# A change to a kernel

A Trainium2 kernel in raw Bass. Each change is traced through the code before it is run; then its result is given, and at the end why.

## The inputs

From the reference program:

~~~python
D_MODEL = 2048
BATCH = 1
SEQ = 256
DEPTH = 2
DEC_BATCH = 1
DEC_SEQ = 32
PAST_LEN = 256
CHUNK = 64
N_MIXERS = 2
N_LRU_LAYERS = (DEPTH + 1) // 2
N_POOL_LAYERS = DEPTH // 2
D_RNN = D_MODEL
LRU_HEADS = 8
LRU_BLOCK = D_RNN // LRU_HEADS
CONV_WIDTH = 4
LRU_C = 8.0
POOL_WINDOWS = (2, 4, 8, 16)
POOL_GROUPS = 4
POOL_GROUP_DIM = D_MODEL // POOL_GROUPS
POOL_STATE = max(POOL_WINDOWS) - 1
MOE_GROUPS = 4
MOE_EXPERTS_PER_GROUP = 4
N_EXPERTS = MOE_GROUPS * MOE_EXPERTS_PER_GROUP
MOE_TOP_K = 2
D_EXPERT = 512
DEEPNORM_ALPHA = (2.0 * DEPTH) ** 0.25
DEEPNORM_BETA = (8.0 * DEPTH) ** -0.25
LN_EPS = 1e-5
kernel_name = "hawk_pool_hmoe_stream_step"
F32 = jnp.float32
~~~

The reference program's inputs, by name, type and shape:

~~~text
x_prompt: float32 [1, 256, 2048]
x_sample: float32 [1, 32, 2048]
state_lru_h: float32 [1, 1, 2048]
state_lru_conv: float32 [1, 1, 3, 2048]
state_pool: float32 [1, 1, 15, 2048]
lru_w_in: float32 [1, 2048, 4096]
lru_conv_w: float32 [1, 4, 2048]
lru_conv_b: float32 [1, 2048]
lru_w_a: float32 [1, 8, 256, 256]
lru_b_a: float32 [1, 8, 256]
lru_w_x: float32 [1, 8, 256, 256]
lru_b_x: float32 [1, 8, 256]
lru_lambda: float32 [1, 2048]
lru_w_out: float32 [1, 2048, 2048]
pool_w: float32 [1, 4, 512, 512]
pool_scale: float32 [1, 2048]
ln_g: float32 [2, 2, 2048]
ln_b: float32 [2, 2, 2048]
moe_router_g_w: float32 [2, 2048, 4]
moe_router_g_b: float32 [2, 4]
moe_router_e_w: float32 [2, 2048, 16]
moe_router_e_b: float32 [2, 16]
moe_w_gate_up: float32 [2, 16, 2048, 1024]
moe_w_down: float32 [2, 16, 512, 2048]
~~~

## The kernel

This version passes the check below. Parts that the changes do not touch are left out, as marked.

~~~python
import numpy as np
import concourse.bass as bass
from concourse import mybir
from contextlib import ExitStack
F32 = mybir.dt.float32
F32R = mybir.dt.float32r
I32 = mybir.dt.int32
ALU = mybir.AluOpType
ACT = mybir.ActivationFunctionType
AX = mybir.AxisListType
D = 2048
KD = D // 128
TP, TS = 256, 32
T = TP + TS
TILES = [(0, 128), (128, 128), (256, 32)]
# ... lines 16 to 20 left out
NG, NE = 4, 4
# ... lines 22 to 24 left out
ES = 64
# ... lines 26 to 33 left out
NSLOT, SLOT = 6, 4096
# ... lines 35 to 63 left out
ROW_BANK = (0, 1, 2, 3, 7, 5)
# ... lines 65 to 75 left out
TGP = TG + 1
# ... lines 77 to 90 left out
        self.eng, self.sem, self.n, self.i, self.per = eng, sem, 0, None, 0
# ... lines 92 to 102 left out
def encoder_step(nc, A, O):
    ctx = ExitStack()
    with ctx:
        def sb(name, shape, dt=F32):
            return ctx.enter_context(nc.sbuf_tensor(name, shape, dt))
        def sem(name):
            return ctx.enter_context(nc.semaphore(name))
        with nc.sbuf_tensor("ring_lo", [128, NSLOT, SLOT], F32R) as ring_lo:
            pass
        ring = sb("ring", [128, NSLOT, SLOT])
        xT = sb("xT", [128, KD, T])
        z = xT
        with nc.sbuf_tensor("ylo", [128, KD, T], F32R) as ylo:
            pass
        with nc.sbuf_tensor("gate_hi", [128, 3 * D], F32R) as gate_hi:
            pass
        xtok = sb("xtok", [128, 3, D])
        with nc.sbuf_tensor("uc_split", [128, 12 * TGP], F32R) as uc_split:
# ... lines 121 to 127 left out
        ident = sb("ident", [128, 128])
# ... lines 129 to 132 left out
        before = sb("before", [128, 128])
# ... lines 134 to 155 left out
        tstat = sb("tstat", [128, 3, 3])
        tvar, trstd, tnmr = [tstat[:, i, :] for i in range(3)]
# ... lines 158 to 177 left out
        src_now = sb("src_now", [128, 1], I32)
        dst_now = sb("dst_now", [128, 2], I32)
        gslot = sb("gslot", [128, NE])
        zstat = mean[:, 0:24].rearrange("p (a b) -> p a b", a=4)
        zmv = sb("zmv", [128, 2])
# ... lines 183 to 188 stand in the diff
            n = int(np.prod(shape))
            v = tensor[:, at:at + n]
            names = " ".join("abc"[:len(shape)])
            kw = {"abc"[i]: s for i, s in enumerate(shape[1:], 1)}
            return v.rearrange(f"p ({names}) -> p {names}", **kw) if len(shape) > 1 else v
# ... lines 194 to 200 stand in the diff
        xsel = carve(xsel_f, 0, KD, NE * ES)
        up = carve(work, 0, FE)
        act = carve(work, FE, 2, KF * W)
        sel = carve(work, 1280, NE, ES)
        spread_to = carve(work, 1536, NE, W)
        slot_iota = carve(work, 1920, WINS * W)
        slot_gate = carve(work, 2688, WINS * NE)
        slot_rank = carve(work, 2720, (WINS + 1) * NE)
        slot_tok = carve(work, 2756, WINS, 2)
        slot_f = carve(work, 2772, 2, WINS)
        members = carve(work, 2788, 3, NG + NG * NE)
# ... lines 212 to 217 stand in the diff
        pair = carve(arena, 3044, 3, 16)
        th = carve(arena, 0, FE)
        P = carve(arena, FE, 3, WINS * W)
        XS, ZS = xtok[0:W, 0, :], xtok[0:W, 1, :]
        prow = carve(sqm, 0, 3, 128)
        xTf = xT[:, :, :].rearrange("p k t -> p (k t)")
        ln_row = [xTf[0:W, i * D:(i + 1) * D] for i in range(2)]
        res_row = [ln_row, [arena[0:W, FE:FE + D], xtok[0:W, 2, :]]]
# ... lines 226 to 229 left out
        UC, GG, GS, TR, TX, AA = [carve(arena, i * 2 * TGP, 2, TGP)[:, :, 0:TG] for i in range(6)]
        UC_all = carve(arena, 0, 2, TGP)
        UC_lo, UC_hi = [carve(uc_split, i * 2 * TGP, 2, TGP) for i in (3, 5)]
        gates_hi = gate_hi[:, KD * T:KD * T + 1024]
        TL = carve(sqm, 0, 2, TG)
        sq_last = [sqm[:, 0:T], sqm[:, T:2 * T], uext[:, 0, 0:T], uext[:, 1, 0:T]]
        sq_of = {0: [arena[:, i * T:(i + 1) * T] for i in range(KD - 4)] + sq_last, 2: sq_last * (KD // 4)}
        xtf = xtok[:, :, :].rearrange("p i d -> p (i d)")
        yT = carve(xtf, 0, KD, T)
        spare = xtf[:, D:3 * D]
        PX = PW + TP + PW + TS
        pext, pa, pb = [carve(xsel_f, i * 4 * PX, 4, PX) for i in range(3)]
        pdiff = [carve(work, 0, 4, T), carve(arena, D, 4, T)]
# ... lines 243 to 253 left out
        vself = sem("vself")
        tr_full = {i: sem(f"tr_full{i}") for i in (0, 1, 2)}
        tr_act = {i: sem(f"tr_act{i}") for i in (0, 1, 2)}
# ... lines 257 to 268 left out
        z_ready = {i: sem(f"z_ready{i}") for i in (0, 2)}
# ... lines 270 to 278 left out
        two = range(2)
# ... lines 280 to 286 left out
        route_ready = [sem(f"route_ready{i}") for i in two]
        th_ready = [sem(f"th_ready{i}") for i in two]
        gated = [sem(f"gated{i}") for i in two]
        sel_ready = [sem(f"sel_ready{i}") for i in two]
        act_ready = [sem(f"act_ready{i}") for i in two]
        last_ready = [sem(f"last_ready{i}") for i in two]
        vmoe = [sem(f"vmoe{i}") for i in two]
        x_out = [sem(f"x_out{i}") for i in two]
# ... lines 295 to 298 left out
        src_ready = [sem(f"src_ready{i}") for i in two]
        dst_ready = [sem(f"dst_ready{i}") for i in two]
        rows_in = [sem(f"rows_in{i}") for i in two]
        rows_turned = [sem(f"rows_turned{i}") for i in two]
        xsel_even = [sem(f"xsel_even{i}") for i in two]
        xsel_odd = [sem(f"xsel_odd{i}") for i in two]
        act_turned = [sem(f"act_turned{i}") for i in two]
        kept = [sem(f"kept{i}") for i in two]
# ... lines 307 to 321 stand in the diff
        pool_diff = sem("pool_diff")
        out_st = sem("out_st")
        w_in = A["lru_w_in"][0].rearrange("(k p) e -> p k e", p=128)
        w_a = A["lru_w_a"].rearrange("l h i j -> (l h i j)")
        w_x = A["lru_w_x"].rearrange("l h i j -> (l h i j)")
        w_out = A["lru_w_out"][0].rearrange("(k p) e -> p k e", p=128)
        pool_w = A["pool_w"][0].rearrange("g (k p) j -> g p k j", p=128)
        x_rows = [nc.dram_tensor(f"x_rows{l}", (T, D), F32).ap() for l in two]
        n_rows = nc.dram_tensor("n_rows", (T, D), F32).ap()
        gu_w = [A["moe_w_gate_up"][l].rearrange("e d f -> (e d f)") for l in two]
        dn_w = [A["moe_w_down"][l].rearrange("e f d -> (e f d)") for l in two]
# ... lines 333 to 341 left out
        def _(eng):
            xp, xs = A["x_prompt"][0], A["x_sample"][0]
            for i, (t0, m) in enumerate(TILES):
                src = xp[t0:t0 + m, :] if t0 < TP else xs
                eng.dma_start(xtok[0:m, i, :], src).then_inc(x_in[i], 16)
            def rows(v, src):
                r0, q = (v % 8) * KD, v // 8
                eng.dma_start(prow[r0:r0 + src.shape[0], q, :], src).then_inc(prm_in, 16)
# ... lines 350 to 355 left out
            def router_offsets():
                for l in two:
                    eng.dma_start(brow[0:4, l:l + 1], A["moe_router_g_b"][l].rearrange("(j o) -> j o", o=1)).then_inc(brow_in, 16)
                    eng.dma_start(brow[4:20, l:l + 1], A["moe_router_e_b"][l].rearrange("(j o) -> j o", o=1)).then_inc(brow_in, 16)
            def affine_and_zero_rows():
                for l in two:
# ... lines 362 to 364 left out
                for t0, m in TILES:
                    eng.dma_start(n_rows[t0:t0 + m, :].rearrange("t (a c) -> t a c", c=256),
                                  place[0:m, 0:256].unsqueeze(1).to_broadcast([m, D // 256, 256])).then_inc(back_in, 16)
# ... lines 368 to 372 left out
            for h in range(HEADS):
                for j in range(3):
# ... lines 375 to 390 left out
                    else:
                        for a, w in enumerate((w_a, w_x)):
                            src = w[h * (256 * 256):(h + 1) * (256 * 256)].rearrange("(k p j) -> p k j", k=2, p=128)
# ... lines 394 to 409 left out
            def window_loads(l, group, seq, base, first=False):
# ... lines 411 to 413 left out
                for kind, e in WINDOW_ORDER:
                    for c in range(CHUNKS_OF[kind]):
                        w, per_expert = (gu_w[l], D * 2 * FE) if kind == "gu" else (dn_w[l], FE * D)
                        at = snap(group * (NE * per_expert) + (e * per_expert + c * 128 * SLOT))
                        src = w[bass.ds(at, 128 * SLOT)].rearrange("(p f) -> p f", p=128)
                        if first and p == NSLOT:
                            eng.wait_ge(rows_in[l], 16)
                            eng.dma_start(spare, src).then_inc(spare_in, 16)
# ... lines 422 to 432 left out
                        eng.dma_start(ring_at(n), src).then_inc(ring_ready[slot_of(n)], 16)
                        p += 1
            extra = 0
            for l, base in enumerate((C_MOE0, C_MOE1)):
# ... lines 437 to 454 left out
                if l == 0:
# ... lines 456 to 460 left out
                    for c, landed in ((slice(0, D // 2), back_in), (slice(D // 2, D), back_late)):
                        for dst, (t0, m) in zip((xtok[:, 0, c], xtok[:, 2, c], xtok[W:128, 1, c]), TILES):
                            eng.dma_start(dst, n_rows[t0:t0 + m, c]).then_inc(landed, 16)
        @block.gpsimd
        def _(eng):
            eng.memset(ident[:, :], 0.0).then_inc(consts, 1)
# ... lines 467 to 470 left out
            eng.affine_select(out=ident[:, :], in_=ident[:, :], compare_op=ALU.not_equal, fill=1.0, base=0,
# ... lines 472 to 477 left out
            def moe(l):
                def fetch(turn):
                    eng.wait_ge(x_out[l], 48)
                    eng.wait_ge(src_ready[l], turn)
                    eng.indirect_dma_start(xtok[:, 0, :], None, x_rows[l], bass.IndirectOffsetOnAxis(src_now[:, 0:1], 0),
                                           bounds_check=T - 1, oob_is_err=False).then_inc(rows_in[l], 16)
                def put(turn=None):
                    if turn is None:
                        eng.wait_ge(rows_last[l], 1)
                    else:
                        eng.wait_ge(x_out[l], 48)
# ... lines 489 to 494 left out
                    else:
                        eng.indirect_dma_start(O["y_prompt"][0], bass.IndirectOffsetOnAxis(dst_now[0:W, 0:1], 0), ZS, None,
                                               bounds_check=TP - 1, oob_is_err=False).then_inc(rows_out[l], 16)
                        eng.indirect_dma_start(O["y_sample"][0], bass.IndirectOffsetOnAxis(dst_now[0:W, 1:2], 0), ZS, None,
                                               bounds_check=TS - 1, oob_is_err=False).then_inc(rows_out[l], 16)
                def window(turn, first=False):
                    if not first:
                        put(turn)
# ... lines 503 to 508 stand in the diff
                eng.wait_ge(route_ready[l], 1)
                n_win = eng.value_load(route_i[0:1, l, 0:1], min_val=NG, max_val=NG + MORE)
                with eng.Fori(FLAT + 2, n_win + 2) as turn:
                    window(turn)
                if l == 1:
# ... lines 514 to 525 left out
        def _(eng):
            for l in two:
# ... lines 528 to 534 left out
            def rows(v, src):
                r0, q = (v % 8) * KD, v // 8
                eng.dma_start(prow[r0:r0 + src.shape[0], q, :], src).then_inc(prm_in, 16)
# ... lines 538 to 542 left out
            def turn_in(n):
                q, t0 = n % 4, TILES[n // 4][0]
                eng.wait_ge(tr_full[0], n + 1)
                eng.activation(xT[:, 4 * q:4 * q + 4, t0:t0 + 128],
                               ps[:, IN_BANK[n], :].rearrange("p (k c) -> p k c", k=4), ACT.Copy).then_inc(tr_act[0], 1)
# ... lines 548 to 557 stand in the diff
            def high_part(p):
                n, at = ((p // PARTS_HEAD) * 3 + (p % PARTS_HEAD) // PARTS_CHUNK if p < PARTS_LRU else
                         C_OUT + (p - PARTS_LRU) // PARTS_CHUNK), p % PARTS_CHUNK
                if n == 0:
                    eng.wait_ge(first_in[at], 16)
                elif at == 0:
                    eng.wait_ge(ring_ready[slot_of(n)], ready_at(n))
                eng.wait_ge(parts_used, p + 1)
                eng.activation(whi[:, p % NPART, :], ring_at(n)[:, at * PART:(at + 1) * PART], ACT.Copy)\
                   .then_inc(hi_ready, 1)
            def high_of_x(q):
                eng.activation(yhi[:, 4 * q:4 * q + 4, 0:TP], xT[:, 4 * q:4 * q + 4, 0:TP], ACT.Copy).then_inc(xs_hi, 1)
            eng.wait_ge(tr_act[0], 3)
# ... lines 571 to 573 left out
            eng.activation(xT[:, :, TP:T], ps[:, TAIL_BANK, :].rearrange("p (k c) -> p k c", k=KD), ACT.Copy)\
               .then_inc(tr_act[0], 1)
            eng.wait_ge(tr_act[0], 4)
            eng.activation(yhi[:, :, TP:T], xT[:, :, TP:T], ACT.Copy).then_inc(xs_tail_hi, 1)
# ... lines 578 to 581 left out
            eng.wait_ge(tr_act[0], 5)
# ... lines 583 to 587 left out
            for a in range(2):
                eng.wait_ge(init_tr, 1 + a)
                eng.activation(wrT[:, :, a * 10:a * 10 + 10, :].rearrange("p l j k -> p j l k"),
                               ps[:, 2 + a, 0:320].rearrange("p (j l k) -> p j l k", j=10, l=2), ACT.Copy).then_inc(init_cp, 1)
            eng.wait_ge(init_tr, 3)
            eng.activation(poolpre[:, :, :].rearrange("p r k -> p (r k)"), ps[:, 7, 0:KD * PW], ACT.Copy)\
               .then_inc(init_cp, 1)
            eng.wait_ge(init_tr, 4)
            eng.activation(prmT[:, 0:336], ps[:, 5, 0:336], ACT.Copy).then_inc(init_cp, 1)
            eng.wait_ge(derived, 1)
            eng.activation(sp[1][:, :], sp[0][:, :], ACT.Exp, scale=-1.0).then_inc(lam_exp, 1)
            def gelu_tanh(h):
                eng.wait_ge(gin_ready, h + 1)
                eng.activation(GG[:, :, 0:T], GS[:, :, 0:T], ACT.Tanh, scale=0.7978845608028654)\
                   .then_inc(gtanh_ready, 1)
            for h in range(HEADS):
# ... lines 604 to 607 left out
                for b in range(2):
                    eng.activation(uext[:, b, CW - 1:CW - 1 + TP], ps[:, b, 0:TP], ACT.Copy)
                    eng.activation(uext[:, b, TP + 2 * (CW - 1):UX], ps[:, b, TP:T], ACT.Copy)\
                       .then_inc(u_copied, 1)
                for p in range(8, 12):
                    high_part(h * PARTS_HEAD + p)
                    if p == 8:
# ... lines 615 to 617 left out
                        eng.activation(gates_hi, ring_at(n)[:, 0:1024], ACT.Copy).then_inc(gates_hi_ready, 1)
                    if p == 9:
                        eng.wait_ge(uc_ready, h + 1)
                        eng.activation(UC_hi[:, :, :], UC_all[:, :, :], ACT.Copy).then_inc(uc_hi_ready, 1)
# ... lines 622 to 627 left out
                for b in range(2):
                    blk = h * 2 + b
                    eng.activation(TR[:, b, :], ps[:, 4 + b, 0:TG], ACT.Tanh, scale=0.5,
                                   bias=half_ba[:, bass.ds(blk, 1)])
                    last = eng.activation(TX[:, b, :], ps[:, 6 + b, 0:TG], ACT.Tanh, scale=0.5,
                                          bias=half_bx[:, bass.ds(blk, 1)])
                last.then_inc(ri_read, 1)
                eng.wait_ge(ri_read, h + 2)
                for b in range(2):
                    blk = h * 2 + b
                    c = c_lam[:, bass.ds(blk, 1)]
                    eng.activation(AA[:, b, :], TR[:, b, :], ACT.Exp, scale=c, bias=c)
                    last = eng.activation(TL[:, b, :], TR[:, b, :], ACT.Tanh, scale=c, bias=c)
# ... lines 641 to 644 left out
                eng.activation(TL[:, :, :], TL[:, :, :], ACT.Sqrt, scale=-1.0, bias=tiny[:, 0:1])\
                   .then_inc(mult_ready, 1)
            eng.wait_ge(head_done, HEADS + 1)
            eng.activation(yhi[:, 14:KD, :], yT[:, 14:KD, :], ACT.Copy).then_inc(yhi_ready, 1)
            def squares(n, blocks):
                for k in blocks:
                    eng.wait_ge(z_ready[n], k + 1)
# ... lines 652 to 659 left out
            def layer_norm(n):
                squares(n, range(12, KD))
                eng.wait_ge(stat_done[n], 1)
                eng.activation(msq[:, 0:T], ps[:, 6, 0:T], ACT.Copy).then_inc(sums_copied, 1)
                eng.wait_ge(var_ready[n], 1)
                eng.activation(trstd, tvar, ACT.Sqrt).then_inc(std_ready[n], 1)
            def moe(l):
                if l == 0:
                    eng.wait_ge(brow_in, 128)
# ... lines 669 to 677 stand in the diff
                eng.wait_ge(ex_in, 2 * l + 1)
                eng.activation(r4[1][:, :, :], r4[0][:, :, :], ACT.Exp).then_inc(ex_out, 1)
                eng.wait_ge(ex_in, 2 * l + 2)
                eng.activation(r1[3][:, :, :], r1[2][:, :, :], ACT.Exp).then_inc(ex_out, 1)
                if l == 0:
                    eng.wait_ge(cstT_full, 1)
                    eng.activation(cstT[:, :], ps[:, 6, 128:256], ACT.Copy).then_inc(cstT_ready, 1)
# ... lines 685 to 689 left out
                eng.wait_ge(x_out[l], 48)
                eng.wait_ge(rows_in[l], 16)
                if l == 0:
                    for dst, name in zip(res_row[0], ("ln_g", "ln_b")):
                        eng.dma_start(dst, A[name][0, 0:1, :].to_broadcast([W, D])).then_inc(ln_row_in, 16)
                if l == 1:
                    for i, name in enumerate(("ln_g", "ln_b")):
                        eng.dma_start(ln_row[i], A[name][1, 1:2, :].to_broadcast([W, D])).then_inc(ln_row_in, 16)
                base = C_MOE0 if l == 0 else C_MOE1
                def even_rows(w, q):
                    eng.wait_ge(rows_turned[l], w * PAIRS + (q + 1))
                    for b in range(2):
                        k = 2 * q + b
                        last = eng.activation(xsel[:, k, :], ps[:, 6, b * 256:(b + 1) * 256], ACT.Identity,
                                              scale=affine_of[:, l, 0, k:k + 1], bias=affine_of[:, l, 1, k:k + 1])
                    last.then_inc(xsel_even[l], 1)
                def take_last(used):
                    for r, c in enumerate(LAST_OF_BANK):
                        eng.wait_ge(parts_used, used - BANK_LEFT[r])
                        last = eng.activation(last_block[c * QB:(c + 1) * QB, :], ps[3 * QB:4 * QB, 2 + r, :], ACT.Copy)
# ... lines 710 to 713 left out
                def normalise(done, done_sem):
                    if l == 0:
                        eng.wait_ge(znorm_ready[l], done)
                        eng.activation(ZS, ZS, ACT.Identity, scale=zr[0:W, :], bias=zn[0:W, :]).then_inc(done_sem, 1)
                def window(w, first=False, own=False, ahead=False):
# ... lines 719 to 732 left out
                    eng.activation(spread_to[0:ES, :, :], ps[0:ES, 7, 0:NE * W].rearrange("p (e s) -> p e s", e=NE),
                                   ACT.Copy).then_inc(act_ready[l], 1)
                    for e in range(NE):
                        eng.wait_ge(parts_used, seq * PARTS_WIN + (parts0 + GU_END[e]))
                        eng.activation(th[0:ES, :], ps[0:ES, e % 2, :], ACT.Tanh, scale=0.5)
                        eng.activation(up[0:ES, :], ps[ES:2 * ES, e % 2, :], ACT.Copy).then_inc(th_ready[l], 1)
# ... lines 739 to 742 left out
                        eng.activation(act[:, e % 2, :], ps[:, 6 + e % 2, 0:KF * W], ACT.Copy).then_inc(act_ready[l], 1)
                        if e == 0 and first:
                            eng.wait_ge(places_done, l + 1)
                            eng.activation(places_raw, ps[:, 5, RAW_AT:RAW_AT + WINS * W // 4], ACT.Copy).then_inc(places_out, 1)
                        if e == 0 and first and l == 1:
                            eng.wait_ge(slots_full, 3 * l + 3)
                            eng.dma_start(res_row[1][0], A["ln_g"][1, 0:1, :].to_broadcast([W, D])).then_inc(ln_row_in, 16)
                            eng.wait_ge(parts_used, seq * PARTS_WIN + (parts0 + (NSLOT + 1) * PARTS_CHUNK))
                            eng.dma_start(res_row[1][1], A["ln_b"][1, 0:1, :].to_broadcast([W, D])).then_inc(ln_row_in, 16)
# ... lines 752 to 765 left out
                if l == 0:
                    act_extra.append(eng.snap(n_win - NG))
                    eng.wait_ge(znorm_ready[0], n_win)
                    for q in range(2):
                        c = slice(q * 512, (q + 1) * 512)
                        eng.activation(ZS[:, c], ZS[:, c], ACT.Identity, scale=zr[0:W, :], bias=zn[0:W, :])\
                           .then_inc(rows_last[0], 1)
                    for k in range(0, KD, 2):
                        eng.wait_ge(back_turned, k + 1)
                        g, b = (V_LNG + 1) * KD + k, (V_LNB + 1) * KD + k
                        eng.activation(xT[:, k, :], ps[:, BACK_BANK[k % 8], 0:T], ACT.Identity, scale=prmT[:, g:g + 1],
                                       bias=prmT[:, b:b + 1]).then_inc(x_ready[1], 1)
# ... lines 778 to 780 left out
            for q in range(4):
                eng.wait_ge(pst_full, q + 1)
                eng.activation(prow_out[:, q * 512:(q + 1) * 512], ps[0:PT, 4, :], ACT.Copy)\
# ... lines 784 to 788 left out
            eng.dma_start(O["pool_sample"][0, 0], prow_out[TS:PT, :]).then_inc(out_st, 16)
# ... lines 790 to 794 left out
        def _(eng):
            mm = nc.tensor.matmul
            eng.wait_ge(consts, 9)
            def turn_in(n):
                i, q = n // 4, n % 4
                for b in range(4):
                    k = 4 * q + b
                    last = nc.tensor.transpose(ps[:, IN_BANK[n], b * 128:(b + 1) * 128],
# ... lines 803 to 818 stand in the diff
                    nc.tensor.transpose(ps[:, 3, 0:128], ident[:, :], ident[:, :])
            stay_warm(14)
            eng.wait_ge(x_in[0], 16)
            for n in range(4):
                turn_in(n)
# ... lines 824 to 827 left out
            eng.wait_ge(tr_act[0], 1)
# ... lines 829 to 832 left out
            eng.wait_ge(tr_act[0], 2)
            for k in range(KD):
                last = nc.tensor.transpose(ps[:, TAIL_BANK, k * TS:(k + 1) * TS], xtok[0:TS, 2, k * 128:(k + 1) * 128],
                                           ident[0:TS, 0:TS])
            last.then_inc(tr_full[0], 1)
            eng.wait_ge(wr_in, 64)
            for a in range(2):
                for j in range(a * 10, a * 10 + 10):
                    src = wg_row[:, :, j] if j < 4 else we_row[:, :, j - 4]
                    last = nc.tensor.transpose(ps[:, 2 + a, (j % 10) * 32:(j % 10 + 1) * 32], src, ident[0:32, 0:32])
# ... lines 843 to 845 left out
            for a in range(2):
                last = nc.tensor.transpose(ps[:, 7, a * 120:(a + 1) * 120], pstrow[:, a, :], ident[0:120, 0:120])
# ... lines 848 to 850 left out
            for q in range(3):
                r = 128 if q < 2 else 80
                last = nc.tensor.transpose(ps[:, 5, q * 128:q * 128 + r], prow[0:r, q, :], ident[0:r, 0:r])
            last.then_inc(init_tr, 1)
            for h in range(HEADS):
                for j in range(2):
# ... lines 857 to 863 left out
                    for q in range(PARTS_CHUNK):
# ... lines 865 to 870 left out
                        for k in range(4 * q, 4 * q + 4):
                            for b in range(2):
# ... lines 873 to 875 left out
                                mm(o, hi, yhi[:, k, :], start=(k == 0), stop=False)
# ... lines 877 to 904 left out
            def sum_blocks(n, r):
# ... lines 906 to 913 left out
                elif n == 2:
# ... lines 915 to 917 left out
                for j in range(4):
                    at = (n // 2) * 20 * KD + 4 * r + j
                    last = mm(ps[32 * j:32 * (j + 1), 5, 0:T], wr_all[:, at:at + 31 * KD + 1:KD], z[:, 4 * r + j, :],
# ... lines 921 to 923 left out
            def total(n):
                eng.wait_ge(sums_copied, n + 2)
                for a, partial in enumerate((mean, msq)):
                    for i in range(3):
                        last = mm(ps[:, 7, 3 * a + i:3 * a + i + 1], partial[:, i * 128:(i + 1) * 128], ones[:, 0:1],
                                  start=True, stop=True)
                last.then_inc(stat_done[n], 1)
            for i in range(N_OUT):
                n = C_OUT + i
                if i >= 2:
                    eng.wait_ge(z_ready[0], 2 * (i - 1))
                if i == 1:
                    eng.wait_ge(router_ready, 1)
                    for l in two:
                        for a in range(2):
                            last = mm(ps[:, 5, 32 + (2 * l + a) * 20:32 + (2 * l + a + 1) * 20],
                                      scol[:, l, a:a + 1].to_broadcast([20, 128]), ident[0:20, 0:20], start=True, stop=True)
# ... lines 941 to 943 left out
                for q in range(PARTS_CHUNK):
# ... lines 945 to 948 left out
                    for k in range(4 * q, 4 * q + 4):
# ... lines 950 to 952 left out
                        for b in range(2):
# ... lines 954 to 956 left out
                            mm(o, hi, yhi[:, k, :], start=(k == 0), stop=False)
                            mm(o, hi, ylo[:, k, :], start=False, stop=False)
                            last = mm(o, lo, yhi[:, k, :], start=False, stop=(k == KD - 1))
                    last.then_inc(parts_used, 1)
            def stay_awake(n):
                for _ in range(n):
                    mm(ps[:, 2, 0:T], ones[:, :], prmT[:, 0:T], start=True, stop=True)
            def moe(l):
                eng.wait_ge(lgT_ready, l + 1)
                for i, (t0, m) in enumerate(TILES):
                    last = mm(ps[0:m, 6, i * 32:i * 32 + 20], lgT[:, t0:t0 + m], fold[:, :], start=True, stop=True)
                last.then_inc(lg_done, 1)
                rows_of_x(1 + l)
                eng.wait_ge(oh_ready, 2 * l + 1)
                m = NG + NG * NE
                mm(ps[:, 4, 0:3 * m], before[:, :], members[:, :, :].rearrange("p i m -> p (i m)"), start=True, stop=False,
                   skip_group_check=True)
                mm(ps[:, 4, m:3 * m], ones[:, :], members[:, 0:2, :].rearrange("p i m -> p (i m)"), start=False, stop=False,
                   skip_group_check=True)
                mm(ps[:, 4, 2 * m:3 * m], ones[:, :], members[:, 0, :], start=False, stop=True, skip_group_check=True)\
                    .then_inc(cnt_done, 1)
                if l == 0:
                    eng.wait_ge(cst_done, 1)
                    nc.tensor.transpose(ps[:, 6, 128:256], cst[:, :, :].rearrange("p b j -> p (b j)"), ident[:, :])\
                        .then_inc(cstT_full, 1)
                base = C_MOE0 if l == 0 else C_MOE1
                def slots(at, m, c0):
                    for i in range(3):
                        last = mm(ps[0:W, 5, at:at + m], P[:, i, 0:W], vals[:, i, c0:c0 + m], start=(i == 0), stop=(i == 2))
                    last.then_inc(slots_full, 1)
                def places_of_all():
                    for i in range(3):
                        for c in range(4):
                            last = mm(ps[c * QB:(c + 1) * QB, 5, RAW_AT:RAW_AT + WINS * W // 4], vals[:, i, :],
# ... lines 991 to 993 left out
                def turn_places():
                    for h in range(WINS // 4):
                        last = nc.tensor.transpose(ps[0:W, 5, 64 + h * 128:64 + (h + 1) * 128],
                                                   places_raw[:, h * W:(h + 1) * W], ident[:, :])
                    last.then_inc(slots_full, 1)
                def select_rows(w, q):
# ... lines 1000 to 1002 left out
                    if q >= 2:
                        eng.wait_ge(xsel_odd[l] if q % 2 else xsel_even[l], w * (PAIRS // 2) + (q // 2))
                    for b in range(2):
                        k = 2 * q + b
                        last = mm(ps[:, 6 + q % 2, b * 256:(b + 1) * 256], XS.rearrange("s (c p j) -> s c j p", c=4, j=4)[:, k // 4, k % 4, :],
# ... lines 1008 to 1016 stand in the diff
                def window(w, first=False, own=False, ahead=False):
                    seq = w if l == 0 else w + pe_extra[0]
                    def turn_spread():
                        for e in range(NE):
                            last = nc.tensor.transpose(ps[0:ES, 7, e * W:(e + 1) * W], sel[0:W, e, :], ident[0:W, 0:W])
                        last.then_inc(act_turned[l], 1)
                    def turn_act(e):
                        eng.wait_ge(gated[l], w * NE + (e + 1))
                        eng.wait_ge(act_ready[l], w * (NE + 1) + 1)
                        for f in range(KF):
                            last = mm(ps[:, 6 + e % 2, f * W:(f + 1) * W], th[0:ES, :].rearrange("s (c p j) -> s c j p", c=2, j=2)[:, f // 2, f % 2, :],
                                      spread_to[0:ES, e, :], start=True, stop=True)
                        last.then_inc(act_turned[l], 1)
                    for i, (kind, e, q) in enumerate(WINDOW_PARTS):
# ... lines 1031 to 1036 left out
                        if first and i == OVER_AT:
                            eng.wait_ge(oh_ready, 2 * l + 2)
                            over = r4[4]
                            mm(ps[:, 4, 0:3 * NG], before[:, :], over[:, :, :].rearrange("p i g -> p (i g)"), start=True,
                               stop=False, skip_group_check=True)
                            mm(ps[:, 4, NG:3 * NG], ones[:, :], over[:, 0:2, :].rearrange("p i g -> p (i g)"), start=False,
                               stop=False, skip_group_check=True)
                            mm(ps[:, 4, 2 * NG:4 * NG], ones[:, :], over[:, 0:1, :].to_broadcast([128, 2, NG]), start=False,
                               stop=False, skip_group_check=True)
                            for j in (1, 2):
                                last = mm(ps[:, 4, 3 * NG:4 * NG], ones[:, :], over[:, j, :], start=False, stop=(j == 2),
# ... lines 1048 to 1144 left out
            for g in range(NG):
# ... lines 1146 to 1155 left out
                for b in range(4):
                    if g >= 1:
                        eng.wait_ge(z_ready[2], 4 * (g - 1) + b + 1)
# ... lines 1159 to 1168 left out
        def _(eng):
# ... lines 1170 to 1214 left out
            for n in (1, 3, 5, 7):
                q, t0 = n % 4, TILES[n // 4][0]
# ... lines 1217 to 1281 left out
            for h in range(HEADS):
# ... lines 1283 to 1346 left out
                STT(yT[:, bass.ds(h * 2, 2), 0:TP], GG[:, :, 0:TP], 0.5, TR[:, :, 0:TP], ALU.mult, ALU.mult)
                STT(yT[:, bass.ds(h * 2, 2), TP:T], GG[:, :, TP:T], 0.5, TR[:, :, TG - TS:TG], ALU.mult, ALU.mult)\
                    .then_inc(head_done, 1)
                lk.check()
            def out_add(i):
                eng.wait_ge(parts_used, NPART + PARTS_LRU + (i + 1) * PARTS_CHUNK)
                for b in range(2):
                    k = 2 * i + b
                    STT(z[:, k, :], xT[:, k, :], ALPHA, ps[:, k % 4, 0:T], ALU.mult, ALU.add).then_inc(z_ready[0], 1)
# ... lines 1356 to 1363 left out
            for part in range(NPART, PARTS_OUT):
# ... lines 1365 to 1367 left out
                if part == NPART + 1:
                    keep_state(HEADS - 1)
                    for l in two:
                        gain = prmT[:, (V_LNG + 2 * l) * KD:(V_LNG + 2 * l + 1) * KD]
                        ins = TT_(wrT[:, l, :, :], wrT[:, l, :, :], gain.unsqueeze(1).to_broadcast([128, 20, KD]), ALU.mult)
                    eng.wait_ge(router_sums, 2)
                    V.tensor_copy(srow[:, :, :, :], ps[:, 5, 32:112].rearrange("p (l a j) -> p l a j", l=2, a=2)).then_inc(router_ready, 1)
                    signal(cst_done, 1)
            for i in range((PARTS_OUT - 1 - NPART) // PARTS_CHUNK, N_OUT):
                out_add(i)
            eng.wait_ge(z_ready[0], KD)
# ... lines 1379 to 1384 stand in the diff
                eng.wait_ge(lgT_done, l + 1)
                eng.wait_ge(back_in, 48)
                V.tensor_copy(lgT[:, :], ps[:, 5, 0:T]).then_inc(lgT_ready, 1)
                eng.wait_ge(stat_done[n], 2)
                tmean, tmsq = ps[:, 7, 0:3], ps[:, 7, 3:6]
                link(V.tensor_copy(tnmr, tmean))
                link(TT_(tvar, tnmr, tnmr, ALU.mult))
# ... lines 1392 to 1394 left out
                link(V.reciprocal(trstd, trstd))
                STT(tnmr, tnmr, -1.0, trstd, ALU.mult, ALU.mult).then_inc(cols_ready, 1)
                eng.wait_ge(cols_ready, l + 1)
                for i in range(3):
                    ins = STT(shift_of[:, i, :], srow[:, l, 0, :], tnmr[:, i:i + 1], srow[:, l, 1, :], ALU.mult, ALU.add)
                link(ins)
                eng.wait_ge(lg_done, l + 1)
                for i, (t0, m) in enumerate(TILES):
                    ins = STT(logit[0:m, i, :], ps[0:m, 6, i * 32:i * 32 + 20], trstd[0:m, i:i + 1], shift_of[0:m, i, :],
                              ALU.mult, ALU.add)
                link(ins)
            def bc(v, n):
                return v.to_broadcast([128, 3, n])
            def first_max(out, v, m):
                link(V.tensor_reduce(m, v, AX.X, ALU.max))
                link(TT_(out, v, m.unsqueeze(2).to_broadcast([128, 15, 4]), ALU.is_equal))
                link(TT_(out, out, firstw[:, :].unsqueeze(1).to_broadcast([128, 15, 4]), ALU.mult))
                link(V.tensor_reduce(first_at, out, AX.X, ALU.max))
                link(TT_(out, out, first_at.unsqueeze(2).to_broadcast([128, 15, 4]), ALU.is_equal))
            def moe(l):
# ... lines 1415 to 1419 left out
                TT_(r4[0][:, :, :], lg, tops[:, :, 0:1].to_broadcast([128, 3, 4]), ALU.subtract).then_inc(ex_in, 1)
# ... lines 1421 to 1424 left out
                for i in range(3):
                    ins = TT_(members[:, i, NG:].rearrange("p (g j) -> p g j", g=4),
                              Gh[:, i, :].unsqueeze(2).to_broadcast([128, 4, 4]), masked[:, 5 * i + 1:5 * i + 5, :], ALU.mult)
# ... lines 1428 to 1431 left out
                link(TT_(gw[:, :, :], Gh, gidx[:, :].unsqueeze(1).to_broadcast([128, 3, 4]), ALU.mult))
# ... lines 1433 to 1547 left out
                def choose(lk, ranks):
                    lk(TS_(rslot[0:W, :], ranks, -1.0, None, ALU.add))
                    TT_(sel[0:W, :, :], iota_f[0:W, 0:ES].unsqueeze(1).to_broadcast([W, NE, ES]),
                        rslot[0:W, :].unsqueeze(2).to_broadcast([W, NE, ES]), ALU.is_equal).then_inc(sel_ready[l], 1)
# ... lines 1552 to 1565 left out
                def row_scale(done):
# ... lines 1567 to 1569 left out
                    if l == 0:
                        STT(zn[0:W, :], zmv[0:W, 0:1], -1.0, zr[0:W, :], ALU.mult, ALU.mult).then_inc(znorm_ready[l], 1)
                def row_affine(h):
                    c = slice(h * 1024, (h + 1) * 1024)
                    STT(ZS[:, c], ZS[:, c], zmv[0:W, 0:1], ln_row[0][:, c], ALU.subtract, ALU.mult).then_inc(vaff[l], 1)
                def row_finish(done, h, done_sem):
                    c = slice(h * 1024, (h + 1) * 1024)
                    eng.wait_ge(vaff[l], done * 2 + (h + 1))
# ... lines 1578 to 1587 left out
                def window(w, first=False, own=False, ahead=False):
# ... lines 1589 to 1623 left out
                    for e in range(NE):
                        eng.wait_ge(th_ready[l], w * NE + (e + 1))
                        lk(STT(th[0:ES, :], th[0:ES, :], 1.0, ps[0:ES, e % 2, :], ALU.add, ALU.mult))
                        TT_(th[0:ES, :], th[0:ES, :], up[0:ES, :], ALU.mult).then_inc(gated[l], 1)
# ... lines 1628 to 1696 left out
                else:
                    eng.wait_ge(znorm_ready[0], n_win)
# ... lines 1699 to 1702 left out
            def pool_add(g):
# ... lines 1704 to 1706 left out
                for b in range(4):
                    k = 4 * g + b
                    c = V_SCALE * KD + k
                    STT(z[:, k, :], ps[:, b, 0:T], prmT[:, c:c + 1], z[:, k, :], ALU.mult, ALU.add)\
                        .then_inc(z_ready[2], 1)
# ... lines 1712 to 1715 left out
            def pool_prepare(g):
# ... lines 1717 to 1722 left out
                src = pext
                for j in range(g + 1):
# ... lines 1725 to 1728 left out
                    src = dst
                if g >= 2:
                    eng.wait_ge(z_ready[2], 4 * (g - 1))
# ... lines 1732 to 1739 left out
            for k in range(1, KD, 2):
                eng.wait_ge(back_turned, k + 1)
                g, b = (V_LNG + 1) * KD + k, (V_LNB + 1) * KD + k
                TS_(xT[:, k, :], ps[:, BACK_BANK[k % 8], 0:T], prmT[:, g:g + 1], prmT[:, b:b + 1], ALU.mult, ALU.add).then_inc(x_odd, 1)
# ... lines 1744 to 1771 left out
~~~

## The check

Each version is built for the chip and then run in the instruction-level simulator with its race detector on. The run must end, and the outputs must be finite and agree with the reference within bounds. A version can fail by a data race, a semaphore race, a deadlock, NaN or inf, wrong values, a read of memory that it has not written, or a refusal by the build. The simulator fills memory that was never written with NaN and refuses most reads of bytes that still belong to an earlier tile.

## Change 1, to the kernel above

~~~diff
--- before.py
+++ after.py
@@ -183,6 +183,7 @@
         zr = sb("zr", [128, 1])
         zn = sb("zn", [128, 1])
         route_f = sb("route_f", [128, 8])
+        sample_stat = sb("sample_stat", [128, 2])
         route_i = sb("route_i", [1, 2, 8], I32)
         ps = ctx.enter_context(nc.psum_tensor("ps", [128, 8, 512], F32))
         def carve(tensor, at, *shape):
@@ -194,7 +195,7 @@
         with nc.sbuf_tensor("work", [128, NPART * PART], F32) as work:
             pass
         whi = sb("whi", [128, NPART, PART], F32R)
-        with nc.sbuf_tensor("xsel", [128, KD * NE * ES], F32) as xsel_f:
+        with nc.sbuf_tensor("xsel", [128, KD * T], F32) as xsel_f:
             pass
         operands = sb("operands", [128, KD * T], F32R)
         yhi = carve(operands, 0, KD, T)
@@ -212,6 +213,8 @@
         rslot = carve(work, 2848, NE)
         places_raw = carve(work, 2852, WINS * W // 4)
         last_block = carve(work, 3584, 512)
+        four_of = carve(work, 3044, TS, 4)
+        sample = carve(xsel_f, KD * NE * ES, 4, TS, 4)
         Gh = members[:, :, 0:NG]
         best, second, masked = [carve(arena, 2816 + i * 60, 15, 4) for i in range(3)]
         top, runner, first_at = [carve(arena, 2996 + i * 15, 15) for i in range(3)]
@@ -307,15 +310,16 @@
         z_done = [sem(f"z_done{i}") for i in two]
         zvar_ready = [sem(f"zvar_ready{i}") for i in two]
         zstd_ready = [sem(f"zstd_ready{i}") for i in two]
-        znorm_ready = [sem(f"znorm_ready{i}") for i in two]
+        znorm_ready = {0: sem("znorm_ready0")}
         rows_ready = [sem(f"rows_ready{i}") for i in two]
         rows_last = [sem(f"rows_last{i}") for i in two]
         rows_out = [sem(f"rows_out{i}") for i in two]
         vrow = [sem(f"vrow{i}") for i in two]
         vscale = [sem(f"vscale{i}") for i in two]
-        vaff = [sem(f"vaff{i}") for i in two]
+        vaff = {1: sem("vaff1")}
         vgate = [sem(f"vgate{i}") for i in two]
         ln_row_in = sem("ln_row_in")
+        sample_ready, four_done, four_copied = sem("sample_ready"), sem("four_done"), sem("four_copied")
         back_in, back_late, back_turned, x_odd = sem("back_in"), sem("back_late"), sem("back_turned"), sem("x_odd")
         cst_done, cstT_full, cstT_ready = sem("cst_done"), sem("cstT_full"), sem("cstT_ready")
         pst_full, pst_copied = sem("pst_full"), sem("pst_copied")
@@ -503,6 +507,8 @@
                     eng.wait_ge(x_out[l], 48)
                     eng.wait_ge(kept[l], turn)
                     fetch(turn)
+                eng.wait_ge(z_ready[2 * l], KD)
+                eng.tensor_copy(sample, xT[:, :, TP:T].rearrange("p (c q) t -> p q t c", c=4)).then_inc(sample_ready, 1)
                 fetch(1)
                 for w in range(FLAT):
                     window(w + 2, w == 0)
@@ -548,10 +554,10 @@
             def evacuate_rows(which, part):
                 for n in part:
                     i, q = n // 4, n % 4
-                    m = TILES[i][1]
                     eng.wait_ge(tr_full[which], n + 1)
-                    eng.activation(xtok[0:m, i, q * 512:(q + 1) * 512], ps[0:m, ROW_BANK[n % 6], :], ACT.Identity,
-                                   scale=trstd[0:m, i:i + 1], bias=tnmr[0:m, i:i + 1]).then_inc(tr_act[which], 1)
+                    scale, bias = (trstd[:, i:i + 1], tnmr[:, i:i + 1]) if i < 2 else (sample_stat[:, 0:1], sample_stat[:, 1:2])
+                    eng.activation(xtok[:, i, q * 512:(q + 1) * 512], ps[:, ROW_BANK[n % 6], :], ACT.Identity,
+                                   scale=scale, bias=bias).then_inc(tr_act[which], 1)
             turn_in(0)
             turn_in(2)
             turn_in(4)
@@ -669,9 +675,18 @@
                 eng.wait_ge(cols_ready, l + 1)
                 def rows(i):
                     t0, m = TILES[i]
-                    evacuate_rows(1 + l, range(4 * i, 4 * i + 4))
-                    eng.wait_ge(tr_act[1 + l], 4 * i + 4)
-                    eng.dma_start(x_rows[l][t0:t0 + m, :], xtok[0:m, i, :]).then_inc(x_out[l], 16)
+                    last = min(4 * i + 4, 9)
+                    if i == 2:
+                        eng.wait_ge(four_done, l + 1)
+                        eng.activation(sample_stat[:, :], ps[:, 6, 256:258], ACT.Copy).then_inc(four_copied, 1)
+                        eng.wait_ge(four_copied, l + 1)
+                    evacuate_rows(1 + l, range(4 * i, last))
+                    eng.wait_ge(tr_act[1 + l], last)
+                    if i < 2:
+                        eng.dma_start(x_rows[l][t0:t0 + m, :], xtok[:, i, :]).then_inc(x_out[l], 16)
+                    else:
+                        eng.dma_start(x_rows[l][t0:t0 + m, :].rearrange("t (c d) -> (t c) d", c=4), xtok[:, i, 0:512])\
+                            .then_inc(x_out[l], 16)
                 rows(0)
                 rows(1)
                 rows(2)
@@ -803,16 +818,20 @@
                                                xtok[:, i, k * 128:(k + 1) * 128], ident[:, :])
                 last.then_inc(tr_full[0], 1)
             def rows_of_x(which):
-                for n in range(12):
+                for n in range(9):
                     i, q = n // 4, n % 4
-                    t0, m = TILES[i]
                     if n == 4:
                         eng.wait_ge(cols_ready, which)
                     elif n >= 6:
                         eng.wait_ge(tr_act[which], n - 5)
+                    if n == 8:
+                        mm(ps[:, 6, 256:258], four_of[0:TS, :, :].rearrange("s t c -> s (t c)"), tstat[0:TS, 1:3, 2],
+                           start=True, stop=True).then_inc(four_done, 1)
+                        eng.wait_ge(sample_ready, which)
                     for b in range(4):
-                        last = nc.tensor.transpose(ps[0:m, ROW_BANK[n % 6], b * 128:(b + 1) * 128],
-                                                   xT[:, 4 * q + b, t0:t0 + m], ident[:, :])
+                        src = (xT[:, 4 * q + b, i * 128:(i + 1) * 128] if i < 2 else
+                               sample[:, b, :, :].rearrange("p t c -> p (t c)"))
+                        last = nc.tensor.transpose(ps[:, ROW_BANK[n % 6], b * 128:(b + 1) * 128], src, ident[:, :])
                     last.then_inc(tr_full[which], 1)
             def stay_warm(n):
                 for _ in range(n):
@@ -1008,9 +1027,9 @@
                                   sel[0:W, :, :].rearrange("p e j -> p (e j)"), start=True, stop=True)
                     last.then_inc(rows_turned[l], 1)
                 eng.wait_ge(P_ready, 2 * l + 1)
-                eng.wait_ge(tr_act[1 + l], 12)
+                eng.wait_ge(tr_act[1 + l], 6)
                 slots(0, 2 + NE, 0)
-                eng.wait_ge(tr_act[1 + l], 12)
+                eng.wait_ge(tr_act[1 + l], 9)
                 if l == 0:
                     eng.wait_ge(cstT_ready, 1)
                 stay_awake(8)
@@ -1379,6 +1398,7 @@
             eng.wait_ge(parts_used, NPART + PARTS_LRU + PARTS_OUT)
             def layer_norm(n):
                 l = n // 2
+                V.tensor_copy(four_of[0:TS, :, :], ident[0:TS, 0:TS].unsqueeze(2).to_broadcast([TS, TS, 4]))
                 eng.wait_ge(stat_done[n], 1)
                 V.tensor_copy(mean[:, 0:T], ps[:, 7, 0:T]).then_inc(sums_copied, 1)
                 link(V.memset(logit[:, :, :], 0.0))
~~~

### Trace

1. The diff, hunk by hunk.
- `sample_stat` [128, 2] is added, 8 bytes a partition.
- `xsel` grows from 4096 to KD*T = 4608 columns, in a block freed before `operands`, which has the same size.
- `four_of` is work columns 3044..3171; `sample` is xsel columns 4096..4607.
- `znorm_ready` keeps key 0 only and `vaff` key 1 only; three semaphores are new.
- GpSimd copies the sample columns of xT before `fetch(1)`.
- ACT evacuates 9 pieces instead of 12, copies the sample statistics out of bank 6, and stores tile 2 as [128, 512].
- PE transposes 9 pieces and adds a small matmul into `ps[:, 6, 256:258]`.
- The PE waits on `tr_act` become 6 and 9.
- Vector writes `four_of` at the start of `layer_norm`.

2. Is the new layout right? `"p (c q) t -> p q t c"` with c=4 gives sample[p, q, t, c] = xT[p, 4c+q, 256+t].
- At n=8 block b transposes `sample[:, b, :, :]`, 32*4 = 128 columns. Output row 4t+c, column 128b+p, therefore holds feature (4c+b)*128+p = 512c + (128b+p).
- The store views x_rows[256:288] as `"t (c d) -> (t c) d"`, so row 4t+c is token t, features 512c onwards. They agree.
- Row t=31, c=3 is partition 127, the last.

3. Are the row statistics right? `four_of[s, t, c]` is ident[s, t] repeated four times. The stationary operand is [32, 128] and the moving operand `tstat[0:TS, 1:3, 2]` is [32, 2].
- `tvar, trstd, tnmr` are tstat[:, 0], [:, 1] and [:, 2], so the columns are trstd and tnmr of tile 2.
- Output row 4t+c receives token t's pair, which ACT uses as scale and bias. The values match.

4. Are the operands of that matmul written in time? PE waits `cols_ready` >= which at n=4, before n=8.
- Vector signals it on the `tnmr` STT, after the linked `reciprocal` of trstd. The `four_of` copy is earlier on the same in-order queue, with linked instructions between.
- ident was filled by GpSimd. PE waited `consts` 9 long before, and Vector has waited for PE's `parts_used`, so a chain exists.

5. Does `four_of` overwrite live bytes? work shares storage with whi.
- For l=0 the write follows the wait on parts_used for every LRU and output part, so PE's whi reads are over.
- In work, places_raw is 768/4 = 192 columns from 2852 and ends at 3044; last_block starts at 3584. Columns 3044..3171 lie between.
- The pool's `pdiff[0]` stops at 4*288 = 1152.

6. Does `sample` overwrite live bytes? Columns 4096..4607 lie in yhi blocks 14 and 15.
- GpSimd waits z_ready[0] >= 16. Each z_ready follows an out_add that waited for its matmuls, and the sixteenth needs all of them, so yhi is dead.
- xsel proper ends at 16*256 = 4096. In the pool, PX = 15+256+15+32 = 318, and three buffers of 1272 end at 3816.
- For l=1 the wait is z_ready[2] >= 16, after pool_add's last block.
- xT is refilled by the ln_row loads only after x_out is 48. That needs the tile 2 store, which needs sample_ready, so the GpSimd read is over.

7. Can the GpSimd wait deadlock? x_out needs sample_ready, which needs only z_ready from Vector. fetch(1) waited x_out at the same place already, so the new wait is met earlier. For l=1, GpSimd arrives after finishing l=0, which does not depend on layer 1's rows.

8. Counts. tr_full reaches 9.
- ACT's rows(0) waits for 4, rows(1) for 8, rows(2) for min(12, 9) = 9.
- PE's bank reuse: n=6 waits tr_act 1, n=7 waits 2, n=8 waits 3, and bank ROW_BANK[2] was emptied by activation 2.
- `slots` uses bank 5, now last used by n=5, so 6 is exact. stay_awake in bank 2 follows the wait for 9, which covers n=8.
- x_out still gets 3*16 = 48. A hidden wait for 12 would hang; none is printed.

9. xtok tile 2 is now written on all 128 partitions, columns 0..511. Those are yT/ylo columns 4096..4607, whose matmul readers finished before z_ready. gates_hi starts at 4608. The spare load waits rows_in, after x_out.

10. Bank 6. `ps[:, 6, 256:258]` shares a bank with the logits in columns 0..83, which Vector reads after `cols_ready` and `lg_done`. Is the four_of matmul ordered after those reads?
- PE's waits before it are cols_ready (signalled before the logit STTs) and tr_act 3 (ACT only). sample_ready comes after the matmul. No printed semaphore orders it behind the logit reads.
- The bytes are disjoint, but the Trainium skill's PSUM page counts any two engines in the same bank and quadrant at the same time as a collision.
- Timing: after cols_ready Vector has three tiny STTs, a link, then three 20-column STTs, about 1 µs. PE needs three ACT evacuations of 512 columns, each about 0.6 µs by the ScalarE page, near 2 µs. An actual overlap is unlikely; an order is not proven.
- start=True clears bits, but every earlier group in bank 6 is closed, so no values are lost.

11. ACT's copy of 256:258 against PE's cstT transpose into 128:256: PE first waits oh_ready, which follows Vector's long routing chain. The deciding lines are left out. The bytes are disjoint too. select_rows into bank 6 follows tr_act 9, and ACT's copy precedes that.

12. Removed semaphores: znorm_ready[l] is guarded by `l == 0`, or uses 0 literally, in printed lines. vaff[l] appears in row_affine and row_finish, which carry no printed guard; their callers are left out. The semaphore total rises by one.

13. Operand legality: the GpSimd copy has three free dimensions and SBUF operands only. ACT reads PSUM as fp32 on 128 partitions. The matmul output is two fp32 columns.

14. Forecast: layout, counts and aliasing close. The riskiest access is the four_of matmul into bank 6 beside the logit reads. It touches other bytes, and `eng.wait_ge(tr_act[which], n - 5)` keeps it later in time without a formal order. A pass is likelier, with a bank-conflict report the main alternative.

Verdict before the run: it passes the check (chance of passing: 64 in 100).

### Result

The version failed with a data race.

~~~text
PsumBankConflict: PSUM bank conflict (core 0): PE WRITE(ps) and the earlier DVE READ(ps) both use PSUM bank 6, partitions 0-31, and nothing orders them: the earlier instruction is DVE instruction #433 and engine PE is only synchronized with DVE instructions through #427.
Prior Instruction I-10202 : DVE TensorScalarPtr out=[dt.float32@logit_set+40:[[60, 32], [1, 20]]] in=[dt.float32@ps_set+3136:[[4096, 32], [1, 20]], dt.float32@tstat_set+5:[[9, 32], [1, 1]], dt.float32@shift_of_set+40:[[60, 32], [1, 20]]] op0=AluOpType.mult reverse0=False op1=AluOpType.add reverse1=False apply_transpose=False is_tensor_scalar_addr=False is_scalar_tensor_tensor=True is_tensor_tensor_scan=False negate_second_output=False  update:S[vself]++1
Current Instruction I-5546 :  PE Matmult wait:S[tr_act1]>=3 out=[dt.float32@ps_set+3328:[[4096, 128], [1, 2]]] in=[dt.float32@tstat_set+5:[[9, 32], [3, 2]], dt.float32@work_set+3044:[[4096, 32], [1, 128]]] start_tensor_calc=True stop_tensor_calc=True tile_size=(32, 128) tile_position=(0, 0)  update:S[four_done]++1
~~~

## Trying a fix

Step 10 found it: PE's `four_of` matmul, behind `tr_act1` >= 3, is unordered against the third logit STT, DVE #433; PE knows DVE through #427. Bank 4 is absent from `ROW_BANK`, and its next printed writes follow `oh_ready`, so moving the pair there needs no wait.

~~~diff
--- before.py
+++ after.py
@@ -679,5 +679,5 @@
                     if i == 2:
                         eng.wait_ge(four_done, l + 1)
-                        eng.activation(sample_stat[:, :], ps[:, 6, 256:258], ACT.Copy).then_inc(four_copied, 1)
+                        eng.activation(sample_stat[:, :], ps[:, 4, 256:258], ACT.Copy).then_inc(four_copied, 1)
                         eng.wait_ge(four_copied, l + 1)
                     evacuate_rows(1 + l, range(4 * i, last))
@@ -826,5 +826,5 @@
                         eng.wait_ge(tr_act[which], n - 5)
                     if n == 8:
-                        mm(ps[:, 6, 256:258], four_of[0:TS, :, :].rearrange("s t c -> s (t c)"), tstat[0:TS, 1:3, 2],
+                        mm(ps[:, 4, 256:258], four_of[0:TS, :, :].rearrange("s t c -> s (t c)"), tstat[0:TS, 1:3, 2],
                            start=True, stop=True).then_inc(four_done, 1)
                         eng.wait_ge(sample_ready, which)
~~~

Vector's earlier bank 4 accesses lie before `cols_ready`, and ACT's before `tr_act` 3. The next PE write follows `oh_ready`, which likely needs `ex_out`, sent by ACT after its copy. No count, wait or space total changes. The risk is a left-out use of bank 4, or a second fault in the unchecked `sample` and `four_of` storage, most of all in layer 1; a pass is still likelier. Chance of passing: 76 in 100.

The patched version failed with a data race.

~~~text
PsumBankConflict: PSUM bank conflict (core 0): Activation READ(ps) and the earlier PE WRITE(ps) both use PSUM bank 4, partitions 0-31, and nothing orders them: the earlier instruction is PE instruction #2736 and engine Activation is only synchronized with PE instructions through #2729. Two engines may not access one 2048-byte PSUM bank within the same 32-partition quadrant at the same time, reads included and whether or not their bytes overlap (here partitions 0-127 on PE and 0-127 on Activation): the bank is one single-ported RAM per partition and the hardware does not arbitrate. On trn2 the NEFF runs to completion and NRT reports TRAINIUM_NC_ERROR_TYPE_PSUM_COLLISION (NRT_EXEC_COMPLETED_WITH_ERR, code 1004), a colliding read can return corrupted data and a colliding Activation or DVE write is mostly dropped; measured for every pairing of a PE write, an Activation read or write and a DVE read or write in one block, clean across quadrants and across banks. Order the two with a semaphore wait, or put them on different banks. (neuron-cc's scheduler fences such pairs, in a pass concours
~~~

### A second try, on top of the first

The first fault is gone, but the patch fell short: bank 4 is written sooner than it assumed. The message, cut at its end, says ACT reads bank 4 unordered behind PE #2736 and knows PE only through #2729. If #2729 is the `four_of` matmul, four transposes of n=8 are #2730 to #2733 and the three `cnt_done` matmuls #2734 to #2736. The read is thus most likely the `sample_stat` copy. PE reaches those matmuls through `oh_ready`, which evidently comes before `ex_out` and so without the copy, while ACT may still be in `rows(1)`. PE has to wait for the copy before it writes bank 4 again. `four_copied` marks its end, so a PE wait for l + 1 after `rows_of_x(1 + l)` supplies the order, and for Vector through `cnt_done`.

~~~diff
--- before.py
+++ after.py
@@ -987,4 +987,5 @@
                 last.then_inc(lg_done, 1)
                 rows_of_x(1 + l)
+                eng.wait_ge(four_copied, l + 1)
                 eng.wait_ge(oh_ready, 2 * l + 1)
                 m = NG + NG * NE
~~~

The copy needs only `four_done` and ACT's first eight evacuations, all fed by PE before this wait, so no cycle arises. `four_copied` rises once a layer, and layer 1's increment follows a matmul behind PE's first wait. Bank 4 then passes in order from `four_of` matmul to copy to counting matmuls. What remains is a hidden fault in later code or in the `sample` and `four_of` storage. Chance of passing: 80 in 100.

The patched version passed the check.

The run confirms the bank move together with the wait; the move alone failed, the wait alone was not tried, and the patched version was not run on a chip. It cures the fault. Given up: the counting matmuls no longer overlap the copy. "needs no wait" was false, and "likely needs `ex_out`" was a guess that the second run contradicts. "The copy needs only `four_done` and ACT's first eight evacuations" omits ACT's wait on `cols_ready`; PE waits for the same count at n=4, before the new wait, so it adds no cycle. That earlier accesses to bank 4 by Vector lie before `cols_ready`, and those by ACT before `tr_act` 3, rests partly on left-out lines; the last run reports no conflict there.

## Why change 1 failed

Two engines' accesses to one PSUM bank and quadrant need a semaphore between them, even where the bytes differ. The first message states this rule for its pair, and the Trainium skill's PSUM page has the same one. `cols_ready` is incremented before the logit reads, so it cannot carry their completion. Before the change, `rows_of_x` never touched bank 6, and the next printed PE write there followed `oh_ready`.

The same rule holds after the read: a later PE write to the bank must wait for ACT's copy, which `oh_ready` does not carry.

On a chip an overlap would collide, and the PSUM page says that nothing arbitrates. Three ACT evacuations probably delay the matmul past the short reads, so harm is possible but unlikely (not run).

The trace in hindsight. Step 10 wrote "No printed semaphore orders it behind the logit reads", then weighed durations. Step 14 turned that into a forecast of a pass. The false assumption was that a likely gap in time counts as order, while the check fails "a data race".

The printed code was enough: `tr_act` is incremented by ACT, which on this path waits for PE's `tr_full` and, of Vector's semaphores, only for `cols_ready`. Neither wait carries the completion of the reads.

The timing was loose too. By the ScalarE page's formula an ACTIVATE of 512 columns with two pointer operands takes about 0.8 µs, not 0.6.

Step 11 leaned on the same assumption: for ACT's copy out of bank 6 against the `cstT` transpose it offered a long Vector chain and disjoint bytes. The second run bears on that chain: in bank 4 `oh_ready` did not order the counting matmuls after the copy. The `cstT` transpose, which besides `oh_ready` waits for Vector's `cst_done`, was therefore likely unordered against the copy as well. In the patched version the copy is out of bank 6.

To carry over. When a change adds a matmul into spare columns of a PSUM bank, find the semaphore incremented after the other engine's last access to that bank and quadrant, and the one that holds the next access there by a different engine behind the new read. Disjoint columns and an estimated gap in time do not order the two.
